# A change to a kernel

A Trainium2 kernel in raw Bass. Each change is traced through the code before it is run; then its result is given, and at the end why.

## The inputs

From the reference program:

~~~python
D_MODEL = 1024
BATCH = 1
SEQ = 256
DEPTH = 2
CHUNK = 64
QBLOCK = 128
HEAD_DIM = 64
N_GROUPS = 4
GROUP_HEADS = D_MODEL // (N_GROUPS * HEAD_DIM)
GROUP_WIDTH = GROUP_HEADS * HEAD_DIM
D_MIX = N_GROUPS * GROUP_WIDTH
IDX_HEADS = 8
IDX_DIM = 32
TOPK_MAX = 256
T5_BUCKETS = 32
T5_MAX_DIST = 128
Q_LORA = 192
KV_LORA = 128
MLA_NOPE = HEAD_DIM
MLA_ROPE = HEAD_DIM // 2
MLA_V = HEAD_DIM
ROPE_THETA = 10000.0
LEFT_CHUNKS = 8
MAX_REL = 256
N_EXPERTS = 64
TOP_K = 8
D_EXPERT = D_MODEL // 4
D_SHARED = D_EXPERT
ROUTED_SCALE = 2.5
ALPHA = (2 * DEPTH) ** 0.25
BETA = (8 * DEPTH) ** -0.25
LN_EPS = 1e-5
RMS_EPS = 1e-6
IN_SIZES = (3 * GROUP_WIDTH, GROUP_HEADS, 3 * GROUP_WIDTH, IDX_HEADS * IDX_DIM, IDX_DIM, IDX_HEADS,
            Q_LORA, KV_LORA, MLA_ROPE, 3 * GROUP_WIDTH)
IN_SPLITS = tuple(int(v) for v in np.cumsum(IN_SIZES)[:-1])
D_IN = sum(IN_SIZES)
kernel_name = 'hybrid_fox_dsa_mla_chunkband_moe_deepnorm'
_drawn_inputs = setup_inputs
def setup_inputs(seed: int = 0) -> dict:
    key = jax.random.key(seed)
    ks = jax.random.split(key, 20)
    def nrm(k, shape, scale):
        return jax.random.normal(k, shape, jnp.float32) * scale
    return {
        'x': nrm(ks[0], (BATCH, SEQ, D_MODEL), 1.0),
        'w_in': nrm(ks[1], (DEPTH, D_MODEL, D_IN), D_MODEL ** -0.5),
        'b_forget': jax.random.uniform(ks[2], (DEPTH, GROUP_HEADS), jnp.float32, 1.0, 4.0),
        'mla_q_norm': 1.0 + nrm(ks[3], (DEPTH, Q_LORA), 0.02),
        'mla_kv_norm': 1.0 + nrm(ks[4], (DEPTH, KV_LORA), 0.02),
        'w_mla_uq': nrm(ks[5], (DEPTH, Q_LORA, GROUP_HEADS * (MLA_NOPE + MLA_ROPE)), Q_LORA ** -0.5),
        'w_mla_ukv': nrm(ks[6], (DEPTH, KV_LORA, GROUP_HEADS * (MLA_NOPE + MLA_V)), KV_LORA ** -0.5),
        't5_rel_bias': nrm(ks[7], (T5_BUCKETS, GROUP_HEADS), 0.5),
        'chunk_rel_bias': nrm(ks[8], (DEPTH, GROUP_HEADS, 2 * MAX_REL + 1), 0.5),
        'w_out': nrm(ks[9], (DEPTH, D_MIX, D_MODEL), BETA * D_MIX ** -0.5),
        'ln1_g': 1.0 + nrm(ks[10], (DEPTH, D_MODEL), 0.02),
        'ln1_b': nrm(ks[11], (DEPTH, D_MODEL), 0.02),
        'w_router': nrm(ks[12], (DEPTH, D_MODEL, N_EXPERTS), D_MODEL ** -0.5),
        'router_bias': nrm(ks[13], (DEPTH, N_EXPERTS), 0.01),
        'w_exp_gu': nrm(ks[14], (DEPTH, N_EXPERTS, D_MODEL, 2 * D_EXPERT), D_MODEL ** -0.5),
        'w_exp_down': nrm(ks[15], (DEPTH, N_EXPERTS, D_EXPERT, D_MODEL), BETA * D_EXPERT ** -0.5),
        'w_sh_gu': nrm(ks[16], (DEPTH, D_MODEL, 2 * D_SHARED), D_MODEL ** -0.5),
        'w_sh_down': nrm(ks[17], (DEPTH, D_SHARED, D_MODEL), BETA * D_SHARED ** -0.5),
        'ln2_g': 1.0 + nrm(ks[18], (DEPTH, D_MODEL), 0.02),
        'ln2_b': nrm(ks[19], (DEPTH, D_MODEL), 0.02),
    }
def setup_inputs(seed=0):
    import zlib
    import numpy as np
    out = dict(_drawn_inputs(seed))
    spreads = {}
    factors = {'mla_q_norm': 8.0, 'mla_kv_norm': 8.0}
    for name, (base, spread) in spreads.items():
        noise = np.random.default_rng([zlib.crc32(name.encode()), seed]).standard_normal(out[name].shape)
        drawn = base * np.exp(spread * noise) if base else spread * noise
        out[name] = __import__('jax').numpy.asarray(drawn.astype(out[name].dtype))
    for name, factor in factors.items():
        out[name] = (out[name] * factor).astype(out[name].dtype)
    return out
~~~

## The kernel

This version passes the check below. Parts that the changes do not touch are left out, as marked.

~~~python
from contextlib import ExitStack
import concourse.bass as bass
from concourse import mybir
F32 = mybir.dt.float32
# ... lines 5 to 10 stand in the diff
P = 128
BIG = -1e30
# ... lines 13 to 17 left out
def build(nc, x, w_in, b_forget, mla_q_norm, mla_kv_norm, w_mla_uq, w_mla_ukv, t5_rel_bias,
          chunk_rel_bias, w_out, ln1_g, ln1_b, w_router, router_bias, w_exp_gu, w_exp_down,
          w_sh_gu, w_sh_down, ln2_g, ln2_b, rope_tab, t5_onehot, ones_row, out):
    _, SEQ, D = x.shape
    DEPTH = w_in.shape[0]
    NE, FF = w_exp_gu.shape[1], w_exp_down.shape[2]
    NT = SEQ // P
    KC = D // P
    FC = FF // P
# ... lines 27 to 56 left out
    NIT = NE // 4
    HALF = P // 2
# ... lines 59 to 69 left out
    B0, B1, A0, C10, C20, A1, C11, C21, BD, AD, C1D, C2D = range(U12)
# ... lines 71 to 76 left out
    with ctx:
        at = [nc.sbuf_base + (-nc.sbuf_base) % 64]
        def sb(name, shape, dt=F32, where=None):
            cur = at if where is None else where
            size = 4
            for n in shape[1:]:
                size *= n
            t = nc.alloc_sbuf_tensor_at(name, shape, dt, offset=cur[0])
            cur[0] += size + (-size) % 32
            return t
# ... lines 87 to 99 left out
        zeros = sb("zeros", [P, P], F32R)
        ones = sb("ones", [P, NE])
# ... lines 102 to 107 stand in the diff
        rank_at = sb("rank_at", [NE, NE])
        rope_base = [at[0]]
        silu = sb("silu", [P, FC, SEQ])
        gated = sb("gated", [P, FC, SEQ])
# ... lines 112 to 117 left out
        silu_b = sb("silu_b", [P, FF])
        silu_c = sb("silu_c", [P, FF])
        a_b = sb("a_b", [P, FF])
        a_c = sb("a_c", [P, FF])
# ... lines 122 to 141 left out
        mo = [shared_base + 4 * KB8]
# ... lines 143 to 148 left out
        at_b_lo = sb("at_b_lo", [P, FC, P], F32R, where=mo)
        at_c = sb("at_c", [P, FC, P], where=mo)
        o_c = sb("o_c", [P, D], where=list(mo))
        o_hi = sb("o_hi", [P, D], F32R, where=mo)
        o_lo = sb("o_lo", [P, D], F32R, where=mo)
# ... lines 154 to 164 stand in the diff
        token_c = sb("token_c", [P, 1], U32, where=mo)
# ... lines 166 to 172 stand in the diff
        key_row = sb("key_row", [NE, NE], where=mo)
        key_col = sb("key_col", [NE, 1], where=mo)
        rank = sb("rank", [NE, 1], where=mo)
        perm = sb("perm", [NE, NE], where=mo)
        o_b = sb("o_b", [P, D], where=list(mo))
# ... lines 178 to 238 left out
        ps = ctx.enter_context(nc.psum_tensor("ps", [P, 8, 512], F32))
        x_rows = nc.dram_tensor("x_by_token", (SEQ + 1, D), F32, kind="Internal").ap()
# ... lines 241 to 247 stand in the diff
        consts_built = sem("consts_built")
# ... lines 249 to 260 left out
        def layer_sem(name, n, start=0):
            s = sem(name)
            PER[s], START[s] = n, start
            return s
# ... lines 265 to 321 left out
        pool_turn = sem("pool_turn")
# ... lines 323 to 334 left out
        first_rows_ps = layer_sem("first_rows_ps", 1)
# ... lines 336 to 346 stand in the diff
        xc_ps = layer_sem("xc_ps", NIT)
        xb_hi_sb = layer_sem("xb_hi_sb", 2 * NIT)
        xc_sb = layer_sem("xc_sb", NIT)
# ... lines 350 to 357 stand in the diff
        c_ready = layer_sem("c_ready", NIT, 1)
# ... lines 359 to 371 left out
        spare_row_stored = sem("spare_row_stored")
# ... lines 373 to 383 left out
        def done(layer, s, k):
            return layer * PER[s] + k + START[s]
        def unit_loaded(layer, k, extra=0):
# ... lines 387 to 395 left out
        def read(sp, layer, k):
            if k < NIN:
                sp.wait_ge(job_ps, done(layer, job_ps, LAST_JOB[k] + 1))
            else:
                sp.wait_ge(outproj_ps, done(layer, outproj_ps, k - NIN + 2))
# ... lines 401 to 421 left out
        PLAN = [(g, place, t) for g, place in GROUPS for t in range(NT)]
# ... lines 423 to 433 left out
        def _(sp):
            for t in range(NT):
                sp.dma_start(x_tok[:, t, :], x[0, t * P:(t + 1) * P, :]).then_inc(x_loaded, 16)
            sp.dma_start(rope_cs[:], rope_tab.rearrange("(t p) a r -> p t a r", p=P)).then_inc(consts_loaded, 16)
            for layer in range(DEPTH):
                for k in range(NEXT):
                    if k == RING:
                        sp.wait_ge(x_next, done(layer, x_next, 0))
                        sp.wait_ge(t5_stored, 16)
                        sp.dma_start(t5_hankel[:], bass.AP(t5_dram.tensor, 0, [[1, P], [HANKEL, NH], [1, SEQ]]))\
                            .then_inc(params_loaded, 16)
                    if k < RING:
                        sp.wait_ge(unit_used, done(layer, unit_used, LAST_USES.index(slot(k)) - RING + 1))
                    else:
                        read(sp, layer, k - RING)
                    if k < NIN:
                        n = UNITS[k][1]
                        sp.dma_start(in_slot(k, n), w_in_unit(layer, k)).then_inc(raw_loaded[slot(k)], 16)
# ... lines 452 to 460 left out
                sp.wait_ge(outproj_ps, done(layer, outproj_ps, 2))
                sp.dma_start(sh_down[:].rearrange("p (c n) -> p c n", c=FC),
                             expert_sources(w_sh_gu[layer], w_sh_down[layer])[2]).then_inc(sh_down_loaded, 16)
                sp.wait_ge(x_mid, done(layer, x_mid, NT))
                sp.dma_start(ln_g[:], ln2_g[layer].partition_broadcast(P)).then_inc(ln2_loaded, 16)
                sp.dma_start(ln_b[:], ln2_b[layer].partition_broadcast(P)).then_inc(ln2_loaded, 16)
                def ranked_expert(it, c):
                    return sp.value_load(order[0:1, bass.ds(it * 4 + c, 1)], min_val=0, max_val=NE - 1)
                def load_piece(it, j, expert):
# ... lines 470 to 481 stand in the diff
                for j in range(RING):
                    if CLASS[j] not in expert:
                        expert[CLASS[j]] = ranked_expert(0, CLASS[j])
                    if j < 4:
                        read(sp, layer, NEXT + j - RING)
                    else:
# ... lines 488 to 494 stand in the diff
                    for j in range(RING, U12):
                        if CLASS[j] not in expert:
                            expert[CLASS[j]] = ranked_expert(it, CLASS[j])
# ... lines 498 to 504 stand in the diff
                    second_half(it, True)
                    expert = {}
                    for j in LAST_USES:
                        if CLASS[j] not in expert:
                            expert[CLASS[j]] = ranked_expert(it + 1, CLASS[j])
                        sp.wait_ge(unit_used, used(layer, it, j + RING))
                        load_piece(it + 1, j, expert)
                        if j == A0:
                            sp.wait_ge(a_ready, done(layer, a_ready, it + 2))
                            sp.sem_inc(order_turn, 1)
                            load_row_a(it + 1)
                second_half(NIT - 1, False)
            sp.wait_ge(x_next, done(DEPTH, x_next, 0))
            for t in range(NT):
                sp.dma_start(out[0, t * P:(t + 1) * P, :], x_tok[:, t, :]).then_inc(x_stored, 16)
            sp.wait_ge(x_stored, 16 * NT)
        @prog.gpsimd
        def _(pool):
# ... lines 523 to 527 left out
            pool.iota(token_row[:], [[1, SEQ]], base=-SEQ, channel_multiplier=0, allow_small_or_imprecise_dtypes=True)
            pool.iota(slot_col[:, 0:1], [[0, 1]], base=1, channel_multiplier=1, allow_small_or_imprecise_dtypes=True)
            for h in range(2):
                pool.drain()
                pool.iota(slot_col[HALF * h:HALF * (h + 1), 1:2], [[0, 1]], base=1, channel_multiplier=1,
                          allow_small_or_imprecise_dtypes=True)
# ... lines 534 to 539 stand in the diff
            for c, (base, step) in enumerate(((0, 1), (NIT, 1), (2 * NIT, 2), (2 * NIT + 1, 2))):
# ... lines 541 to 551 left out
            pool.sem_inc(o_b_free, START[o_b_free])
            pool.sem_inc(o_c_free, START[o_c_free])
            pool.wait_ge(zeros_ready, 1)
            pool.dma_start(x_rows[SEQ].rearrange("(p n) -> p n", n=P), zeros[0:D // P, :].bitcast(F32)).then_inc(spare_row_stored, 16)
            for table in range(2):
# ... lines 557 to 563 stand in the diff
                        full, hi, lo = half_of(k, half)
                        pool.wait_ge(w_hi_ready, done(layer, w_hi_ready, before + half + 1))
# ... lines 566 to 568 left out
                pool.sem_inc(pool_turn, 1)
# ... lines 570 to 576 left out
                for row in (0, P, TABLE, TABLE + P):
                    pool.dma_start(added_rows[row:row + P, :].rearrange("p (c n) -> p c n", n=P),
                                   zeros[:].bitcast(F32).unsqueeze(1).to_broadcast([P, KC, P])).then_inc(sums_cleared, 16)
# ... lines 580 to 582 left out
                for t in range(NT):
                    pool.wait_ge(x_mid, done(layer, x_mid, t + 1))
                    pool.sem_inc(pool_turn, 1)
                    pool.dma_start(x_rows[t * P:(t + 1) * P, :], x_tok[:, t, :]).then_inc(x_rows_stored, 16)
                pool.wait_ge(x_rows_stored, done(layer, x_rows_stored, 16 * NT))
# ... lines 588 to 601 stand in the diff
                    pool.sem_inc(pool_turn, 1)
                    pool.indirect_dma_start(added_rows, bass.IndirectOffsetOnAxis(ap=token_out[:, 0:1], axis=0), o_b[:], None,
                                            compute_op=ALU.add).then_inc(o_b_added, 16)
                    pool.wait_ge(o_b_added, done(layer, o_b_added, it * 16 + 16))
                    pool.sem_inc(o_b_free, 1)
                    pool.wait_ge(c_out_hi_sb, done(layer, c_out_hi_sb, it * 2 + 2))
                    pool.sem_inc(pool_turn, 1)
                    pool.indirect_dma_start(added_rows, bass.IndirectOffsetOnAxis(ap=token_out_c[:, 0:1], axis=0), o_c[:], None,
                                            compute_op=ALU.add).then_inc(o_c_added, 16)
                    pool.wait_ge(o_c_added, done(layer, o_c_added, it * 16 + 16))
                    pool.sem_inc(o_c_free, 1)
# ... lines 613 to 615 left out
                pool.sem_inc(pool_turn, 1)
                pool.dma_start(xg_b[:], added_rows[TABLE:TABLE + P, :]).then_inc(sums_loaded, 16)
                pool.wait_ge(xc_ps, done(layer, xc_ps, NIT))
                pool.sem_inc(pool_turn, 1)
                pool.dma_start(xg_c[:], added_rows[TABLE + P:TABLE + 2 * P, :]).then_inc(sums_loaded, 16)
                pool.wait_ge(sums_loaded, done(layer, sums_loaded, 32 * NT))
                pool.sem_inc(pool_turn, 1)
        @prog.tensor
        def _(pe):
# ... lines 625 to 638 left out
            def three(o, layer, k, token, feature, n, transposed, first):
                wh, wl = high_part(k), in_slot(k, width(k), raw_r)
                for c in range(KC):
                    if first and c % 4 == 0:
                        pe.wait_ge(w_lo_ready, done(layer, w_lo_ready, 2 * SPLIT.index(k) + c // 4 + 1))
# ... lines 644 to 668 left out
            for s in (unit_used, b_t_ps):
                pe.sem_inc(s, START[s])
            for layer in range(DEPTH):
# ... lines 672 to 770 left out
                def out_part(t, chunks, units, first=False, final=False):
                    for u in units:
                        if t == 0 and first:
                            pe.wait_ge(w_lo_ready, done(layer, w_lo_ready, 2 * SPLIT.index(NIN + u) + 2))
# ... lines 775 to 916 left out
                nc.tensor.matmul(ps[:, 2, 0:NE], number[:], perm[:], start=True, stop=True).then_inc(order_ps, 1)
# ... lines 918 to 921 left out
                pe.wait_ge(pos_ready, done(layer, pos_ready, 1))
# ... lines 923 to 931 stand in the diff
                pe.wait_ge(first_rows_sb, done(layer, first_rows_sb, 1))
                pe.sem_inc(rank_turn, 1)
                nc.tensor.matmul(ps[0:NE, 2, :], perm[:], both, start=True, stop=True).then_inc(ranked_ps, 1)
                for b in range(2 * NT):
                    nc.tensor.matmul(ps[:, 4 + b, :], zeros[:], x_hi[:, 0:2, :], start=True, stop=False, skip_group_check=True)
                pe.wait_ge(a_ready, done(layer, a_ready, 1))
# ... lines 938 to 942 left out
                pe.wait_ge(ranked_sb, done(layer, ranked_sb, 1))
# ... lines 944 to 948 left out
                def step(it, final):
# ... lines 950 to 971 left out
                    def pair_piece(u, pair):
                        for j in pair:
                            pe.wait_ge(*piece_loaded(layer, it, j))
                        for i in range(4):
                            c = 4 * u + i
                            for h, j in enumerate(pair):
                                last = nc.tensor.matmul(ps[HALF * h:HALF * (h + 1), 3, :], xc[:, c, HALF * h:HALF * (h + 1)],
                                                        piece_slot(j % RING, u)[:, i, :], start=(c == 0), stop=(c == KC - 1))
                                if i == 3:
                                    last.then_inc(unit_used, 1)
# ... lines 982 to 988 stand in the diff
                    for half in range(2):
                        for c in range(FC):
                            for k, (a, b) in enumerate(((at_b_hi, hi), (at_b_lo, hi), (at_b_hi, lo))):
                                last = nc.tensor.matmul(ps[:, half, :], a[:, c, :], b[:, c, half * 512:(half + 1) * 512],
                                                        start=(c == 0 and k == 0), stop=(c == FC - 1 and k == 2))
                        last.then_inc((b_half_ps, unit_used)[half], 1)
                    pe.wait_ge(c_ready, done(layer, c_ready, it + 1))
                    for c in range(FC):
# ... lines 997 to 1002 stand in the diff
                    for j in (C1D, C2D):
                        pe.wait_ge(*piece_loaded(layer, it, j))
                    for half in range(2):
                        for c in range(FC):
                            for h, j in enumerate((C1D, C2D)):
                                last = nc.tensor.matmul(ps[HALF * h:HALF * (h + 1), 2 + half, :], at_c[:, c, HALF * h:HALF * (h + 1)],
                                                        piece_slot(j % RING, 2)[:, c, half * 512:(half + 1) * 512],
                                                        start=(c == 0), stop=(c == FC - 1))
                                if half == 1 and c == FC - 1:
                                    last.then_inc(unit_used, 1)
# ... lines 1013 to 1025 stand in the diff
                            last = dense_down(1, *weights(AD), (half,))
                            if half == 1:
                                last.then_inc(unit_used, 1)
                            scatter(place_c, 1, (half,)).then_inc(moe_done, 1)
# ... lines 1030 to 1042 left out
        def _(act):
# ... lines 1044 to 1046 left out
            nc.scalar.copy(t5_row[:], ps[0:NH, 7, 0:HANKEL]).then_inc(t5_sb, 1)
            act.wait_ge(t5_sb, 1)
            act.dma_start(t5_dram, t5_row[:]).then_inc(t5_stored, 16)
            for layer in range(DEPTH):
                def split_pre(k, halves=range(2)):
                    s, n = unit_loaded(layer, k)
                    act.wait_ge(s, n)
                    for half in halves:
                        full, hi, _ = half_of(k, half)
                        nc.scalar.copy(hi, full).then_inc(w_hi_ready, 1)
                for b in range(4):
                    act.wait_ge(xt_ps, done(layer, xt_ps, b + 1))
                    nc.scalar.copy(x_hi[:, 2 * b:2 * b + 2, :].rearrange("p c t -> p (c t)"), ps[:, b, :]).then_inc(xt_hi_sb, 1)
                split_pre(1)
                act.wait_ge(x_next, done(layer, x_next, 0))
                REL = chunk_rel_bias.shape[2]
                first = REL // 2 - (P - 1)
# ... lines 1064 to 1086 left out
                def exps(g, t):
                    i = plan(g, t)
                    act.wait_ge(max_ready, done(layer, max_ready, i + 1))
                    for h in range(NH):
                        row = probs[:, i % 2, h, 0:P * (t + 1)]
                        last = nc.scalar.activation(row, row, ACT.Exp, bias=neg_max[:, i % 2, h:h + 1],
                                                    accum_out=row_sum[:, i % 2, h:h + 1])
# ... lines 1094 to 1102 left out
                def mixed_high(g, t):
                    i = plan(g, t)
                    place = PLAN[i][1]
# ... lines 1106 to 1108 left out
                def column_job(j, dst, scale=None):
                    o = bank(j)
                    if scale is None:
                        nc.scalar.copy(dst.rearrange("p a t -> p (a t)"), o).then_inc(job_sb, 1)
                    else:
                        nc.scalar.mul(dst.rearrange("p a t -> p (a t)"), o, scale).then_inc(job_sb, 1)
                def shared_hi(u):
# ... lines 1116 to 1121 left out
                    nc.scalar.copy(w_hi[u][:], src).then_inc(hi_done, 1)
# ... lines 1123 to 1126 left out
                nc.scalar.copy(ik_rows[:], o[:, :, 0:IDM].unsqueeze(2).to_broadcast([P, NT, 4, IDM])).then_inc(ik_rows_sb, 1)
                split_pre(3)
                nc.scalar.mul(iw[:], o[:, :, IDM:IDM + IH], float(IH ** -0.5 * IDM ** -0.5))
                nc.scalar.copy(cq_tok[:], o[:, :, IDM + IH:IDM + IH + QL]).then_inc(job_sb, 1)
                act.wait_ge(ik_ps, done(layer, ik_ps, 1))
                nc.scalar.copy(ik_t[:], ps[:, 4, 0:SEQ]).then_inc(ik_sb, 1)
# ... lines 1133 to 1137 left out
                nc.scalar.copy(ckv_tok[:], o).then_inc(job_sb, 1)
# ... lines 1139 to 1145 left out
                for t in range(NT):
# ... lines 1147 to 1150 left out
                    nc.scalar.copy(f_tok[:, t, :], o[:, GW:GW + NH]).then_inc(job_sb, 1)
# ... lines 1152 to 1179 left out
                nc.scalar.copy(v_tok["mla"][:].rearrange("p t n -> p (t n)"), ps[:, 2, :]).then_inc(mla_v_sb, 1)
# ... lines 1181 to 1235 left out
                for b in range(4):
                    act.wait_ge(xt2_ps, done(layer, xt2_ps, b + 1))
                    nc.scalar.copy(x_hi[:, 2 * b:2 * b + 2, :].rearrange("p c t -> p (c t)"), ps[:, 4 + b, :]).then_inc(x_hi_sb, 1)
# ... lines 1239 to 1245 left out
                def silu_dense(n):
                    act.wait_ge(a_ready, done(layer, a_ready, n))
                    nc.scalar.activation(silu[:].rearrange("p c t -> p (c t)"), ps[:, 0, :], ACT.Silu).then_inc(silu_a_done, 1)
# ... lines 1249 to 1256 left out
                for t in range(NT):
# ... lines 1258 to 1269 stand in the diff
                def gathered_b(it, bank):
                    act.wait_ge(xb_ps, done(layer, xb_ps, it + 1))
                    for half in range(2):
                        nc.scalar.copy(xb_hi[:, 4 * half:4 * half + 4, :].rearrange("p c s -> p (c s)"), ps[:, bank + half, :])\
                            .then_inc(xb_hi_sb, 1)
                def gathered_c(it, bank):
                    act.wait_ge(xc_ps, done(layer, xc_ps, it + 1))
# ... lines 1277 to 1285 left out
                def step(it, final):
                    act.wait_ge(unit_used, used(layer, it, B1))
                    act.wait_ge(b_ready, done(layer, b_ready, it))
                    nc.scalar.activation(silu_b[:], ps[:, 2, 0:FF], ACT.Silu).then_inc(silu_b_done, 1)
                    high(it, A1)
                    act.wait_ge(b_t_ps, done(layer, b_t_ps, it + 1))
                    nc.scalar.copy(at_b_hi[:].rearrange("p c s -> p (c s)"), ps[:, 2, 0:FF]).then_inc(b_t_hi_sb, 1)
# ... lines 1293 to 1298 left out
                    nc.scalar.activation(silu_c[:], ps[:, 3, 0:FF], ACT.Silu).then_inc(silu_c_done, 1)
                    act.wait_ge(b_half_ps, done(layer, b_half_ps, it + 1))
                    act.wait_ge(o_c_free, done(layer, o_c_free, it))
                    if final:
                        nc.scalar.copy(o_hi[:, 0:512], ps[:, 0, :]).then_inc(b_out_hi_sb, 1)
                        act.wait_ge(unit_used, used(layer, it, BD))
                        nc.scalar.copy(o_hi[:, 512:D], ps[:, 1, :]).then_inc(b_out_hi_sb, 1)
                    else:
                        act.wait_ge(o_b_free, done(layer, o_b_free, it))
                        nc.scalar.copy(o_b[:, 0:512], ps[:, 0, :])
                        act.wait_ge(unit_used, used(layer, it, BD))
                        nc.scalar.copy(o_b[:, 512:D], ps[:, 1, :]).then_inc(o_b_ready, 1)
                    act.wait_ge(c_t_ps, done(layer, c_t_ps, it + 1))
# ... lines 1312 to 1318 stand in the diff
                    o = o_hi if final else o_c
                    nc.scalar.copy(o[:, 0:512], ps[:, 2, :]).then_inc(c_out_hi_sb, 1)
                    act.wait_ge(unit_used, used(layer, it, C2D))
# ... lines 1322 to 1327 stand in the diff
                with act.Fori(0, NIT - 1) as it:
# ... lines 1329 to 1334 left out
        def _(dve):
            nc.vector.memset(zeros[:].bitcast(F32), 0.0).then_inc(zeros_ready, 1)
            dve.wait_ge(consts_built, 6)
            def layer_norm(layer, t, bank, signal, roots, ready, scale):
# ... lines 1339 to 1348 left out
                nc.vector.tensor_scalar(rstd[:, t, :], mean_var[:, t, 1:2], LN_EPS, None, ALU.add).then_inc(var_ready, 1)
# ... lines 1350 to 1353 left out
                nc.vector.scalar_tensor_tensor(xt, xt, rstd[:, t, :], ln_b[:], ALU.mult, ALU.add).then_inc(signal, 1)
            for s in (a_ready, b_ready, c_ready, x_next):
                dve.sem_inc(s, START[s])
            for layer in range(DEPTH):
# ... lines 1358 to 1406 left out
                nc.vector.tensor_scalar(f_abs[:], f_abs[:], 1.0, None, ALU.add).then_inc(f_one_ready, 1)
                mark_top(1, 2)
                dve.wait_ge(f_log_ready, done(layer, f_log_ready, 1))
                nc.vector.tensor_tensor_scan(decay[:], f_abs[:], f_neg[:], 0.0, ALU.add, ALU.subtract).then_inc(decay_ready, 1)
# ... lines 1411 to 1465 left out
                def normalize(g, t):
# ... lines 1467 to 1471 left out
                    nc.vector.tensor_tensor(pr, pr, row_inv[:, i % 2, :].unsqueeze(2).to_broadcast([P, NH, P * (t + 1)]),
                                            ALU.mult).then_inc(probs_ready, 1)
# ... lines 1474 to 1534 left out
                nc.vector.tensor_scalar(biased[:], biased[:], TAKEN, None, ALU.is_equal).then_inc(mask_ready, 1)
# ... lines 1536 to 1544 left out
                nc.vector.tensor_scalar(perm[:], rank_at[:], rank[:], None, ALU.is_equal).then_inc(perm_ready, 1)
# ... lines 1546 to 1558 left out
                nc.vector.tensor_tensor_scan(count_t[:], mask_t[:], mask_t[:], 0.0, ALU.add, ALU.max)
                dve.drain()
                nc.vector.tensor_tensor(by_expert[:, 1, :], count_t[:], mask_t[:], ALU.mult).then_inc(pos_ready, 1)
# ... lines 1562 to 1578 stand in the diff
                dve.wait_ge(unit_used, done(layer, unit_used, 2))
                nc.vector.tensor_tensor(gated[:], up, silu[:], ALU.mult)
# ... lines 1581 to 1586 left out
                def gathered_lo(it, bank):
                    for half in range(2):
                        dve.wait_ge(xb_hi_sb, done(layer, xb_hi_sb, it * 2 + (half + 1)))
                        part = xb_lo[:, 4 * half:4 * half + 4, :].rearrange("p c s -> p (c s)")
                        nc.vector.tensor_tensor(part, ps[:, bank + half, :],
                                                xb_hi[:, 4 * half:4 * half + 4, :].rearrange("p c s -> p (c s)"), ALU.subtract)\
                            .then_inc(xb_lo_sb, 1)
                low(0, B0)
# ... lines 1595 to 1605 stand in the diff
                    nc.vector.scalar_tensor_tensor(index[:], spare[:, i:i + 1], base, token[:, i:i + 1], ALU.add, ALU.add)
                def out_lo(ready, sb_done, n, bank):
                    for half in range(2):
                        part = slice(half * 512, (half + 1) * 512)
                        dve.wait_ge(ready, done(layer, ready, n + (half + 1)))
# ... lines 1611 to 1626 stand in the diff
                    nc.vector.tensor_tensor(at_b_lo[:].rearrange("p c s -> p (c s)"), ps[:, 2, 0:FF],
                                            at_b_hi[:].rearrange("p c s -> p (c s)"), ALU.subtract).then_inc(b_t_sb, 1)
                    if not final:
# ... lines 1630 to 1632 left out
                        dve.wait_ge(row_b_loaded, done(layer, row_b_loaded, it * 16 + 16))
                        dve.wait_ge(row_c_loaded, done(layer, row_c_loaded, it * 32 + 32))
                        tokens()
# ... lines 1636 to 1642 stand in the diff
                    dense_gated(it + 1)
                    low(it, AD)
                    if final:
                        dve.wait_ge(sums_loaded, done(layer, sums_loaded, 32 * NT))
# ... lines 1647 to 1653 stand in the diff
                        dve.drain()
                        for t, sums in enumerate((xg_b, xg_c)):
                            nc.vector.tensor_tensor(x_tok[:, t, :], x_tok[:, t, :], sums[:], ALU.add)
# ... lines 1657 to 1664 stand in the diff
                step(NIT - 1, True)
# ... lines 1666 to 1707 left out
~~~

## The check

Each version is built for the chip and then run in the instruction-level simulator with its race detector on. The run must end, and the outputs must be finite and agree with the reference within bounds. A version can fail by a data race, a semaphore race, a deadlock, NaN or inf, wrong values, a read of memory that it has not written, or a refusal by the build. The simulator fills memory that was never written with NaN and refuses most reads of bytes that still belong to an earlier tile.

## Change 1, to the kernel above

~~~diff
--- before.py
+++ after.py
@@ -5,6 +5,7 @@
 F32R = mybir.dt.float32r
 I32 = mybir.dt.int32
 U32 = mybir.dt.uint32
+U8 = mybir.dt.uint8
 ALU = mybir.AluOpType
 ACT = mybir.ActivationFunctionType
 AX_X = mybir.AxisListType.X
@@ -102,6 +103,7 @@
         token_row = sb("token_row", [P, SEQ])
         slot_col = sb("slot_col", [P, 2])
         table_col = sb("table_col", [P, 1])
+        first_gate = sb("first_gate", [P, 2])
         tie_row = sb("tie_row", [NE, NE])
         tie_col = sb("tie_col", [NE, 1])
         number = sb("number", [NE, P])
@@ -154,11 +156,13 @@
         place_b = sb("place_b", [P, SEQ], F32R, where=mo)
         place_c = sb("place_c", [P, SEQ], F32R, where=mo)
         row_a = sb("row_a", [P, SEQ], where=mo)
-        row_b = sb("row_b", [P, 2, SEQ], where=mo)
-        row_c = sb("row_c", [P, 2, SEQ], where=mo)
-        gate_b = sb("gate_b", [P, 1], where=mo)
-        gate_c = sb("gate_c", [P, 1], where=mo)
-        picked = sb("picked", [P, 2, SEQ], where=mo)
+        row_b = sb("row_b", [P, SEQ], U8, where=mo)
+        row_c = sb("row_c", [P, SEQ], U8, where=mo)
+        gate_in = sb("gate_in", [P, 2], where=mo)
+        gate = sb("gate", [P, 2], where=mo)
+        gate_at_b = sb("gate_at_b", [P, 1], U32, where=mo)
+        gate_at_c = sb("gate_at_c", [P, 1], U32, where=mo)
+        gate_base = sb("gate_base", [P, 2], where=mo)
         found = sb("found", [P, 2, SEQ], where=mo)
         token = sb("token", [P, 2], where=mo)
         token_b = sb("token_b", [P, 1], U32, where=mo)
@@ -166,7 +170,8 @@
         token_out = sb("token_out", [P, 1], U32, where=mo)
         token_out_c = sb("token_out_c", [P, 1], U32, where=mo)
         spare = sb("spare", [P, 2], where=mo)
-        ranked = sb("ranked", [NE, 2, SEQ], where=mo)
+        ranked = sb("ranked", [NE, SEQ], where=mo)
+        ranked_place = sb("ranked_place", [NE, SEQ], U8, where=mo)
         by_expert = sb("by_expert", [NE, 2, SEQ], where=mo)
         mask_t = sb("mask_t", [NE, SEQ], where=mo)
         count_t = sb("count_t", [NE, SEQ], where=mo)
@@ -241,7 +246,8 @@
         TABLE = SEQ + 1 + P
         added_rows = nc.dram_tensor("sums_by_token", (2 * TABLE, D), F32, kind="Internal").ap()
         t5_dram = nc.dram_tensor("t5_by_distance", (NH, HANKEL), F32, kind="Internal").ap()
-        ranked_dram = nc.dram_tensor("gates_by_rank", (NE, 2, SEQ), F32, kind="Internal").ap()
+        ranked_dram = nc.dram_tensor("gates_by_rank", ((NE + 1) * SEQ, 1), F32, kind="Internal").ap()
+        place_dram = nc.dram_tensor("places_by_rank", (NE, SEQ), U8, kind="Internal").ap()
         x_loaded = sem("x_loaded")
         consts_loaded = sem("consts_loaded")
         pool_step = sem("pool_step")
@@ -336,11 +342,13 @@
         first_rows_sb = layer_sem("first_rows_sb", 1)
         ranked_ps = layer_sem("ranked_ps", 1)
         ranked_sb = layer_sem("ranked_sb", 1)
-        ranked_stored = layer_sem("ranked_stored", 16)
+        ranked_stored = layer_sem("ranked_stored", 32)
         row_a_loaded = layer_sem("row_a_loaded", 16 * NIT)
         row_b_loaded = layer_sem("row_b_loaded", 16 * (NIT - 1))
         row_c_loaded = layer_sem("row_c_loaded", 32 * (NIT - 1))
         token_ready = layer_sem("token_ready", NIT)
+        gate_loaded = layer_sem("gate_loaded", 32 * NIT)
+        up_read = layer_sem("up_read", NIT)
         xg_b_loaded = layer_sem("xg_b_loaded", 16 * NIT)
         xg_c_loaded = layer_sem("xg_c_loaded", 16 * NIT)
         xb_ps = layer_sem("xb_ps", NIT)
@@ -350,8 +358,8 @@
         xb_lo_sb = layer_sem("xb_lo_sb", 2 * NIT)
         silu_a_done = layer_sem("silu_a_done", 1 + NIT)
         a_ready = layer_sem("a_ready", 1 + NIT, 1)
-        place_b_ready = layer_sem("place_b_ready", NIT)
-        place_c_ready = layer_sem("place_c_ready", NIT)
+        place_b_ready = layer_sem("place_b_ready", 1)
+        place_c_ready = layer_sem("place_c_ready", 1)
         silu_b_done = layer_sem("silu_b_done", NIT)
         silu_c_done = layer_sem("silu_c_done", NIT)
         b_ready = layer_sem("b_ready", NIT, 1)
@@ -470,12 +478,13 @@
                     e = expert[CLASS[j]]
                     sp.dma_start(piece_slot(j % RING, PIECE[j]), expert_sources(w_exp_gu[layer, e], w_exp_down[layer, e])[PIECE[j]])\
                         .then_inc(raw_loaded[j % RING], 16)
+                gate_rows = ranked_dram.rearrange("(r t) a -> r (t a)", t=SEQ)
                 def load_row_a(it):
-                    sp.dma_start(row_a[:], ranked_dram[it * 4, 0].partition_broadcast(P)).then_inc(row_a_loaded, 16)
+                    sp.dma_start(row_a[:], gate_rows[it * 4].partition_broadcast(P)).then_inc(row_a_loaded, 16)
                 def load_rows_bc(it):
-                    sp.dma_start(row_b[:], ranked_dram[it * 4 + 1].partition_broadcast(P)).then_inc(row_b_loaded, 16)
-                    sp.dma_start(row_c[0:HALF], ranked_dram[it * 4 + 2].partition_broadcast(HALF)).then_inc(row_c_loaded, 16)
-                    sp.dma_start(row_c[HALF:P], ranked_dram[it * 4 + 3].partition_broadcast(HALF)).then_inc(row_c_loaded, 16)
+                    sp.dma_start(row_b[:], place_dram[it * 4 + 1].partition_broadcast(P)).then_inc(row_b_loaded, 16)
+                    sp.dma_start(row_c[0:HALF], place_dram[it * 4 + 2].partition_broadcast(HALF)).then_inc(row_c_loaded, 16)
+                    sp.dma_start(row_c[HALF:P], place_dram[it * 4 + 3].partition_broadcast(HALF)).then_inc(row_c_loaded, 16)
                 sp.wait_ge(order_ready, done(layer, order_ready, 1))
                 sp.sem_inc(order_turn, 1)
                 expert = {}
@@ -488,7 +497,7 @@
                         sp.wait_ge(unit_used, done(layer, unit_used, j - 3))
                     load_piece(0, j, expert)
                     if j == A0:
-                        sp.wait_ge(ranked_stored, done(layer, ranked_stored, 16))
+                        sp.wait_ge(ranked_stored, done(layer, ranked_stored, 32))
                         load_row_a(0)
                 def second_half(it, more):
                     expert = {}
@@ -498,7 +507,7 @@
                         sp.wait_ge(unit_used, used(layer, it, j - RING))
                         load_piece(it, j, expert)
                         if j == C11 and more:
-                            sp.wait_ge(place_c_ready, done(layer, place_c_ready, it + 1))
+                            sp.wait_ge(token_ready, done(layer, token_ready, it + 1))
                             sp.sem_inc(order_turn, 1)
                             load_rows_bc(it + 1)
                 with sp.Fori(0, NIT - 1) as it:
@@ -534,6 +543,11 @@
             pool.memset(table_col[0:HALF], float(SEQ))
             pool.memset(table_col[HALF:P], float(SEQ + TABLE))
             pool.drain()
+            pool.memset(first_gate[:, 0:1], float(2 * SEQ))
+            for h in range(2):
+                pool.drain()
+                pool.memset(first_gate[HALF * h:HALF * (h + 1), 1:2], float((3 + h) * SEQ))
+            pool.drain()
             pool.iota(tie_row[:], [[-1, NE]], base=NE - 1, channel_multiplier=0, allow_small_or_imprecise_dtypes=True)
             pool.iota(tie_col[:], [[0, 1]], base=NE - 1, channel_multiplier=-1, allow_small_or_imprecise_dtypes=True)
             pool.iota(number[:], [[0, P]], base=0, channel_multiplier=1, allow_small_or_imprecise_dtypes=True)
@@ -557,7 +571,9 @@
                 row = table * TABLE + SEQ + 1
                 pool.dma_start(added_rows[row:row + P, :].rearrange("p (c n) -> p c n", n=P),
                                zeros[:].bitcast(F32).unsqueeze(1).to_broadcast([P, KC, P])).then_inc(spare_row_stored, 16)
-            pool.wait_ge(spare_row_stored, 48)
+            pool.dma_start(ranked_dram[NE * SEQ:(NE + 1) * SEQ].rearrange("(p n) a -> p (n a)", p=P), zeros[:, 0:SEQ // P].bitcast(F32))\
+                .then_inc(spare_row_stored, 16)
+            pool.wait_ge(spare_row_stored, 64)
             for layer in range(DEPTH):
                 def split_lo(k, before):
                     for half in range(2):
@@ -588,14 +604,20 @@
                 pool.sem_inc(pool_turn, 1)
                 pool.wait_ge(sums_cleared, done(layer, sums_cleared, 32 * NT))
                 pool.sem_inc(pool_turn, 1)
-                def gather(it):
+                def gather(it, first=False):
                     pool.wait_ge(token_ready, done(layer, token_ready, it + 1))
                     pool.sem_inc(pool_turn, 1)
                     pool.indirect_dma_start(xg_b[:], None, x_rows, bass.IndirectOffsetOnAxis(ap=token_b[:, 0:1], axis=0))\
                         .then_inc(xg_b_loaded, 16)
                     pool.indirect_dma_start(xg_c[:], None, x_rows, bass.IndirectOffsetOnAxis(ap=token_c[:, 0:1], axis=0))\
                         .then_inc(xg_c_loaded, 16)
-                gather(0)
+                    if first:
+                        pool.wait_ge(ranked_stored, done(layer, ranked_stored, 32))
+                        pool.sem_inc(pool_turn, 1)
+                    for col, index in enumerate((gate_at_b, gate_at_c)):
+                        pool.indirect_dma_start(gate_in[:, col:col + 1], None, ranked_dram, bass.IndirectOffsetOnAxis(ap=index[:, 0:1], axis=0))\
+                            .then_inc(gate_loaded, 16)
+                gather(0, True)
                 with pool.Fori(0, NIT - 1) as it:
                     gather(it + 1)
                     pool.wait_ge(o_b_ready, done(layer, o_b_ready, it + 1))
@@ -923,9 +945,10 @@
                 pe.wait_ge(gates_t_sb, done(layer, gates_t_sb, 1))
                 pe.wait_ge(order_ready, done(layer, order_ready, 1))
                 both = by_expert[:].rearrange("p a t -> p (a t)")
-                nc.tensor.matmul(ps[:, 3, :], perm[:, 1:2].to_broadcast([NE, P]), both, start=True, stop=True)
+                position = by_expert[:, 1, :]
+                nc.tensor.matmul(ps[:, 3, 0:SEQ], perm[:, 1:2].to_broadcast([NE, P]), position, start=True, stop=True)
                 for h in range(2):
-                    last = nc.tensor.matmul(ps[HALF * h:HALF * (h + 1), 2, :], perm[:, 2 + h:3 + h].to_broadcast([NE, HALF]), both,
+                    last = nc.tensor.matmul(ps[HALF * h:HALF * (h + 1), 2, 0:SEQ], perm[:, 2 + h:3 + h].to_broadcast([NE, HALF]), position,
                                             start=True, stop=True)
                 last.then_inc(first_rows_ps, 1)
                 shared_gate_up(3, (1,))
@@ -982,7 +1005,8 @@
                     pair_piece(0, (C10, C20))
                     dense_piece(1, A1)
                     pair_piece(1, (C11, C21))
-                    pe.wait_ge(a_ready, done(layer, a_ready, it + 2))
+                    pe.wait_ge(silu_a_done, done(layer, silu_a_done, it + 2))
+                    pe.wait_ge(up_read, done(layer, up_read, it + 1))
                     pe.wait_ge(b_t_sb, done(layer, b_t_sb, it + 1))
                     pe.wait_ge(split_done, cast(layer, split_done, it, BD))
                     hi, lo = weights(BD)
@@ -997,6 +1021,7 @@
                         last = nc.tensor.transpose(ps[:, 2, c * P:(c + 1) * P], a_c[:, c * P:(c + 1) * P], ident[:])
                     last.then_inc(c_t_ps, 1)
                     pe.wait_ge(split_done, cast(layer, split_done, it, AD))
+                    pe.wait_ge(a_ready, done(layer, a_ready, it + 2))
                     if not final:
                         dense_down(0, *weights(AD))
                     pe.wait_ge(c_t_sb, done(layer, c_t_sb, it + 1))
@@ -1013,13 +1038,13 @@
                         if half == 0:
                             last.then_inc(c_half_ps, 1)
                     if final:
-                        pe.wait_ge(place_b_ready, done(layer, place_b_ready, it + 1))
+                        pe.wait_ge(place_b_ready, done(layer, place_b_ready, 1))
                         pe.wait_ge(b_out_sb, done(layer, b_out_sb, 2))
                         for t in range(NT):
                             last = scatter(place_b, t)
                         last.then_inc(b_added, 1)
                         dense_down(0, *weights(AD))
-                        pe.wait_ge(place_c_ready, done(layer, place_c_ready, it + 1))
+                        pe.wait_ge(place_c_ready, done(layer, place_c_ready, 1))
                         pe.wait_ge(c_out_sb, done(layer, c_out_sb, 2))
                         scatter(place_c, 0).then_inc(tile0_done, 1)
                         for half in range(2):
@@ -1258,12 +1283,14 @@
                     last = nc.scalar.copy(by_expert[:, 0, t * P:(t + 1) * P], ps[t * NE:(t + 1) * NE, 3, SEQ:SEQ + P])
                 last.then_inc(gates_t_sb, 1)
                 act.wait_ge(first_rows_ps, done(layer, first_rows_ps, 1))
-                nc.scalar.copy(row_b[:].rearrange("p a t -> p (a t)"), ps[:, 3, :])
-                nc.scalar.copy(row_c[:].rearrange("p a t -> p (a t)"), ps[:, 2, :]).then_inc(first_rows_sb, 1)
+                nc.scalar.copy(row_b[:], ps[:, 3, 0:SEQ])
+                nc.scalar.copy(row_c[:], ps[:, 2, 0:SEQ]).then_inc(first_rows_sb, 1)
                 act.wait_ge(ranked_ps, done(layer, ranked_ps, 1))
-                nc.scalar.copy(ranked[:].rearrange("p a t -> p (a t)"), ps[0:NE, 2, :]).then_inc(ranked_sb, 1)
+                nc.scalar.copy(ranked[:], ps[0:NE, 2, 0:SEQ])
+                nc.scalar.copy(ranked_place[:], ps[0:NE, 2, SEQ:2 * SEQ]).then_inc(ranked_sb, 1)
                 act.wait_ge(ranked_sb, done(layer, ranked_sb, 1))
-                act.dma_start(ranked_dram, ranked[:]).then_inc(ranked_stored, 16)
+                act.dma_start(ranked_dram[0:NE * SEQ].rearrange("(r t) a -> r (t a)", t=SEQ), ranked[:]).then_inc(ranked_stored, 16)
+                act.dma_start(place_dram, ranked_place[:]).then_inc(ranked_stored, 16)
                 def high(it, j):
                     act.wait_ge(*piece_loaded(layer, it, j))
                     nc.scalar.copy(w_hi[CAST[j] % 3][:], raw[:, j % RING, 0:UNIT_F]).then_inc(hi_done, 1)
@@ -1312,7 +1339,6 @@
                     nc.scalar.copy(at_c[:].rearrange("p c s -> p (c s)"), ps[:, 2, 0:FF]).then_inc(c_t_sb, 1)
                     if not final:
                         high(it + 1, B0)
-                        high(it + 1, B1)
                     act.wait_ge(c_half_ps, done(layer, c_half_ps, it + 1))
                     if final:
                         act.wait_ge(b_added, done(layer, b_added, 1))
@@ -1322,6 +1348,7 @@
                     nc.scalar.copy(o[:, 512:D], ps[:, 3, :]).then_inc(c_out_hi_sb, 1)
                     if not final:
                         gathered_b(it + 1, 0)
+                        high(it + 1, B1)
                         act.wait_ge(unit_used, used(layer, it, AD))
                         high(it + 1, A0)
                         gathered_c(it + 1, 0)
@@ -1562,17 +1589,20 @@
                 shared_lo(2)
                 def tokens():
                     for i, row in enumerate((row_b, row_c)):
-                        nc.vector.scalar_tensor_tensor(found[:, i, :], row[:, 1, :], slot_col[:, i:i + 1], token_row[:],
+                        nc.vector.scalar_tensor_tensor(found[:, i, :], row[:], slot_col[:, i:i + 1], token_row[:],
                                                        ALU.is_equal, ALU.mult, accum_out=token[:, i:i + 1])
                     dve.drain()
                     nc.vector.tensor_scalar(token_b[:], token[:, 0:1], float(SEQ), None, ALU.add)
-                    nc.vector.tensor_scalar(token_c[:], token[:, 1:2], float(SEQ), None, ALU.add).then_inc(token_ready, 1)
+                    nc.vector.tensor_scalar(token_c[:], token[:, 1:2], float(SEQ), None, ALU.add)
+                    nc.vector.tensor_tensor(gate_at_b[:], token[:, 0:1], gate_base[:, 0:1], ALU.add)
+                    nc.vector.tensor_tensor(gate_at_c[:], token[:, 1:2], gate_base[:, 1:2], ALU.add).then_inc(token_ready, 1)
                 def dense_gated(n):
                     dve.drain()
                     nc.vector.tensor_copy(a_hi[:], gated[:])
                     dve.drain()
                     nc.vector.tensor_tensor(a_lo[:], gated[:], a_hi[:], ALU.subtract).then_inc(a_ready, 1)
                 up = ps[:, 1, :].rearrange("p (c t) -> p c t", c=FC)
+                nc.vector.tensor_copy(gate_base[:], first_gate[:])
                 dve.wait_ge(first_rows_sb, done(layer, first_rows_sb, 1))
                 tokens()
                 dve.wait_ge(silu_a_done, done(layer, silu_a_done, 1))
@@ -1595,11 +1625,6 @@
                 low(0, B1)
                 gathered_lo(0, 2)
                 low(0, A0)
-                def places(place, row, gate, col, one_hot):
-                    if one_hot:
-                        nc.vector.tensor_scalar(place[:], row[:, 1, :], slot_col[:, col:col + 1], None, ALU.is_equal)
-                    return nc.vector.scalar_tensor_tensor(picked[:, col, :], row[:, 1, :], slot_col[:, col:col + 1], row[:, 0, :],
-                                                          ALU.is_equal, ALU.mult, accum_out=gate[:])
                 def out_row(index, i, base):
                     nc.vector.tensor_scalar(spare[:, i:i + 1], token[:, i:i + 1], 0.0, slot_col[:, 0:1], ALU.is_equal, ALU.mult)
                     dve.drain()
@@ -1611,16 +1636,19 @@
                         nc.vector.tensor_tensor(o_lo[:, part], ps[:, bank + half, :], o_hi[:, part], ALU.subtract)\
                             .then_inc(sb_done, 1)
                 def step(it, final):
-                    places(place_b, row_b, gate_b, 0, final).then_inc(place_b_ready, 1)
-                    if not final:
+                    if final:
+                        nc.vector.tensor_scalar(place_b[:], row_b[:], slot_col[:, 0:1], None, ALU.is_equal).then_inc(place_b_ready, 1)
+                        nc.vector.tensor_scalar(place_c[:], row_c[:], slot_col[:, 1:2], None, ALU.is_equal).then_inc(place_c_ready, 1)
+                    else:
                         dve.wait_ge(o_b_free, done(layer, o_b_free, it))
                         out_row(token_out, 0, float(SEQ))
-                    dve.wait_ge(xc_ps, done(layer, xc_ps, it + 1))
-                    places(place_c, row_c, gate_c, 1, final).then_inc(place_c_ready, 1)
+                        nc.vector.tensor_scalar(gate_base[:], gate_base[:], float(4 * SEQ), None, ALU.add)
+                    dve.wait_ge(gate_loaded, done(layer, gate_loaded, it * 32 + 32))
+                    nc.vector.tensor_copy(gate[:], gate_in[:])
                     dve.drain()
                     dve.wait_ge(silu_b_done, done(layer, silu_b_done, it + 1))
                     dve.wait_ge(b_t_ps, done(layer, b_t_ps, it))
-                    nc.vector.scalar_tensor_tensor(a_b[:], silu_b[:], gate_b[:], ps[:, 2, FF:2 * FF], ALU.mult, ALU.mult)\
+                    nc.vector.scalar_tensor_tensor(a_b[:], silu_b[:], gate[:, 0:1], ps[:, 2, FF:2 * FF], ALU.mult, ALU.mult)\
                         .then_inc(b_ready, 1)
                     low(it, A1)
                     dve.wait_ge(b_t_hi_sb, done(layer, b_t_hi_sb, it + 1))
@@ -1636,7 +1664,8 @@
                     low(it, BD)
                     dve.wait_ge(row_a_loaded, done(layer, row_a_loaded, it * 16 + 16))
                     dve.wait_ge(unit_used, used(layer, it, A1))
-                    nc.vector.tensor_tensor(gated[:], up, row_a[:].unsqueeze(1).to_broadcast([P, FC, SEQ]), ALU.mult)
+                    nc.vector.tensor_tensor(gated[:], up, row_a[:].unsqueeze(1).to_broadcast([P, FC, SEQ]), ALU.mult)\
+                        .then_inc(up_read, 1)
                     dve.drain()
                     dve.wait_ge(silu_a_done, done(layer, silu_a_done, it + 2))
                     nc.vector.tensor_tensor(gated[:], gated[:], silu[:], ALU.mult)
@@ -1647,7 +1676,7 @@
                         for t in range(NT):
                             nc.vector.scalar_tensor_tensor(x_tok[:, t, :], x_tok[:, t, :], ALPHA, added[:, t, :], ALU.mult, ALU.add)
                     dve.wait_ge(silu_c_done, done(layer, silu_c_done, it + 1))
-                    nc.vector.scalar_tensor_tensor(a_c[:], silu_c[:], gate_c[:], ps[:, 3, FF:2 * FF], ALU.mult, ALU.mult)\
+                    nc.vector.scalar_tensor_tensor(a_c[:], silu_c[:], gate[:, 1:2], ps[:, 3, FF:2 * FF], ALU.mult, ALU.mult)\
                         .then_inc(c_ready, 1)
                     if final:
                         out_lo(b_out_hi_sb, b_out_sb, 0, 0)
@@ -1657,8 +1686,8 @@
                         out_lo(c_out_hi_sb, c_out_sb, it * 2, 2)
                     else:
                         low(it + 1, B0)
+                        gathered_lo(it + 1, 0)
                         low(it + 1, B1)
-                        gathered_lo(it + 1, 0)
                         low(it + 1, A0)
                 with dve.Fori(0, NIT - 1) as it:
                     step(it, False)
~~~

### Trace

1. Hunks in order.
 - `U8` is added. `first_gate` [P,2] joins the constants.
 - In `mo`, `row_b`/`row_c` become [P,SEQ] U8. `gate_b`, `gate_c` and `picked` go; `gate_in`, `gate`, `gate_at_b/c` and `gate_base` come. `ranked` halves and `ranked_place` U8 comes.
 - `ranked_dram` becomes ((NE+1)*SEQ,1). `place_dram` is new.
 - `ranked_stored` is 32 per layer, `gate_loaded` 32*NIT, `up_read` NIT, `place_*_ready` 1.
 - SP: new row sources; rows b and c wait on `token_ready`.
 - Pool: `first_gate` memsets, a zero tail row, two gate gathers per step.
 - PE: first-row matmuls are 256 wide; the `a_ready` wait moves past the BD product and the c transpose, replaced by `silu_a_done` and `up_read`.
 - ACT: narrower copies, two stores, `high(it+1,B1)` after `gathered_b`.
 - DVE: index arithmetic, no per-step `places`, gate copy, `up_read`, `gathered_lo` before `low(B1)`.

2. Space. `sb` starts with `size = 4` whatever the dtype, so a U8 row of 256 takes 1024 bytes. `mo` changes by -1024 -1024 -2048 for `row_b`, `row_c`, `picked`; `ranked` plus `ranked_place` equals the old `ranked`; five 32-byte cells replace two (+96). The net is -4000. The main region grows by 32 bytes. Names after the change therefore move down; which earlier-phase buffers lie under them is in left-out lines.

3. Are the gate indices right? `token_row` holds t-256, so `token` is t-256 for a filled slot and 0 for an empty one. `first_gate` column 0 is 512: 512+t-256 = 256+t, row 1, token t. Column 1 is 768 on partitions 0-63, giving row 2, and 1024 on 64-127, giving row 3. Each non-final step adds 1024 before `tokens()`, so trip 0 prepares rows 5, 6, 7. At the last set 15 additions have been made: bases 15872, 16128, 16384, giving rows 61, 62, 63. These match `it*4+1`, `+2`, `+3`.

4. What does an empty slot fetch? It fetches the base itself: row 2, token 0 on the first trip, a finite real gate that need not be zero. Its x row is `token_b` = SEQ, and `x_rows[SEQ]` is stored as zeros, so silu(0)*gate*0 is 0. At the end the largest empty index is 16384 = NE*SEQ, inside 16640 rows and filled by the new store of `zeros[:, 0:2]`, p=128 and n=2. Pool waits 64 = 16*4 on `spare_row_stored` before any layer. In bounds and written.

5. Does the first gate gather read DRAM before the store? ACT issues two DMAs, 16 each, after `ranked_sb`; `gather(0, True)` waits 32 on `ranked_stored`, as SP does before `load_row_a(0)`. PER is 32, so layer 1 waits 64. The full count covers both stores, so SP's later `place_dram` reads are covered too.

6. Can DMA traffic on `gate_in` overlap the copy? DVE waits `gate_loaded` at it*32+32, the full sum of both gathers, then copies to `gate`. The next gather waits `token_ready` it+2, raised by `tokens()` later in the same DVE step. So the copy precedes the next write, and next-trip increments cannot fill the present wait. `gate_at_b/c` are rewritten only in `tokens()`, after that wait. Readers of `gate` follow a `dve.drain()`.

7. The removed `dve.wait_ge(xc_ps, ...)`: does it leave `token_c` rewritten while `xg_c`'s gather still reads it? DVE still waits `silu_b_done` it+1 ahead of `tokens()`. On ACT, `gathered_c(it+1, 0)` ends the previous step and waits `xc_ps` before that silu. So for it>=1 the xc transpose, hence the gather, is behind DVE. For trip 0 the opening `gathered_c` call is left out; its position is not printed.

8. Same-engine hazards in DVE. `gate_base` is copied from `first_gate`; `tokens()` drains before the adds. The in-place add in the step is followed by `dve.drain()` before the next use. Pool's memsets of `first_gate` are drained, and DVE waits `consts_built` 6, whose last increments stand in left-out lines after them.

9. Are `row_b`/`row_c` overwritten while read? SP waits `token_ready` it+1, raised after both reads in `tokens()` for that trip. The only other readers are the one-hots in the final step, for the set loaded at it = NIT-2; `more` is False at the end, so nothing overwrites them. DVE's `tokens()` waits `row_b_loaded` it*16+16 and `row_c_loaded` it*32+32, matching one and two DMAs.

10. U8 values: positions are small integers, about 32 per expert on average, and above 255 only if an expert took all 256 tokens. fp32 holds them exactly. Per the Trainium skill's VectorE page the engine computes in fp32 and converts integer operands; `slot_col` is fp32. The U32 sums stay below 16640. ScalarE reads PSUM and writes U8 only to SBUF, so the narrow PSUM write rule is untouched.

11. PE's moved wait. The BD product writes banks 0 and 1. Bank 0's reader is `silu_dense`: count it+2 is the shared one plus it+1 steps. Bank 1's reader is the `up` product, now `.then_inc(up_read, 1)`, awaited at it+1; PER NIT equals one per step. The later multiply touches only `gated` and `silu`, both SBUF. `at_b_*` are under `b_t_sb`. Does any AD product run before `a_hi`/`a_lo`? The `a_ready` it+2 wait stands before `if not final` and before every `dense_down`. Closed in both branches.

12. Could those waits cycle? `up_read` needs `row_a_loaded` and `unit_used` through A1, and PE has issued A1 before waiting. `silu_a_done` needs the earlier `a_ready`. DVE reaches the row loads through `token_ready` of an earlier set. No wait points forward.

13. ACT reorder. `high` calls stay B0, B1, A0, so `hi_done` counts hold. w_hi slots by thirds: B1 reuses BD's, already awaited through `used(layer, it, BD)`. `gathered_b` now precedes B1; DVE mirrors it with `gathered_lo` before `low(B1)`. A cycle would need PE to demand B1's split before `xb_ps`; B0 and B1 consume the xb data, so they come after. The exact PE lines are left out.

14. Narrow first rows: the matmuls write `ps[:, 3, 0:SEQ]` and `ps[..., 2, 0:SEQ]`, and ACT reads exactly those. `ranked_ps` still uses `both`, 512 columns: gates in 0:256, places in 256:512, read so by the two copies. Final `place_*_ready` rises once per layer, matching PER 1.

15. Weighing: no fault is met in the printed lines. The riskiest new access is the gather into `gate_in` with indices in `gate_at_b/c`; `dve.wait_ge(gate_loaded, done(layer, gate_loaded, it * 32 + 32))` together with the later `token_ready` closes it. Remaining risk is the shifted `mo` overlay and unseen lines. The forecast is a pass.

Verdict before the run: it passes the check (chance of passing: 83 in 100).

### Result

The version passed the check. It also gave the right result on a Trainium2 chip.

## Why change 1 passed

A near version failed with a data race:

~~~text
RaceCondition: Serialization hazard (Pool instruction with Q7 core 0 writing SBUF partitions 64-79 then Pool instruction with Q7 core 4 writing SBUF partitions 64-79): the earlier instruction is Pool instruction #16 and engine Pool is only synchronized with Pool instructions through #13 when the current instruction issues; two Q7 cores both reading, or both writing, the same 16 SBUF partitions at the same time can corrupt data and hang the Pool engine (seen on trn2 hardware). Make the Pool engine wait for the earlier instruction's completion before it issues the current one.
Earlier instruction:
[cut]
~~~

From that version to this one:

~~~diff
--- before.py
+++ after.py
@@ -543,6 +543,8 @@
             pool.memset(table_col[0:HALF], float(SEQ))
             pool.memset(table_col[HALF:P], float(SEQ + TABLE))
+            pool.drain()
             pool.memset(first_gate[:, 0:1], float(2 * SEQ))
             for h in range(2):
+                pool.drain()
                 pool.memset(first_gate[HALF * h:HALF * (h + 1), 1:2], float((3 + h) * SEQ))
             pool.drain()
@@ -1595,5 +1597,4 @@
                     nc.vector.tensor_tensor(gate_at_b[:], token[:, 0:1], gate_base[:, 0:1], ALU.add)
                     nc.vector.tensor_tensor(gate_at_c[:], token[:, 1:2], gate_base[:, 1:2], ALU.add).then_inc(token_ready, 1)
-                    nc.vector.tensor_scalar(gate_base[:], gate_base[:], float(4 * SEQ), None, ALU.add)
                 def dense_gated(n):
                     dve.drain()
@@ -1642,4 +1643,5 @@
                         dve.wait_ge(o_b_free, done(layer, o_b_free, it))
                         out_row(token_out, 0, float(SEQ))
+                        nc.vector.tensor_scalar(gate_base[:], gate_base[:], float(4 * SEQ), None, ALU.add)
                     dve.wait_ge(gate_loaded, done(layer, gate_loaded, it * 32 + 32))
                     nc.vector.tensor_copy(gate[:], gate_in[:])
~~~

The riskiest spot is the building of `first_gate` on Pool. The passing kernel already ends `table_col` with a memset on `table_col[HALF:P]`. The change adds a memset on `first_gate[:, 0:1]`, then one on each half.

In a Pool compute instruction the Q7 cores count from the operand's start partition. A [HALF:P] operand gives partitions 64-79 to core 0; a full operand gives them to core 4. Two cores writing those partitions at once is the hazard, even for different tensors. The rule is the message's. The GPSIMD page supplies the missing order: a core may start the next Pool instruction while others still work on the last.

The near version lacked two drains. Its message has core 0 then core 4 on 64-79. That fits `table_col[HALF:P]` followed by `first_gate[:, 0:1]`, likely that pair, since no operands are named. Here `pool.drain()` separates them. The drains inside the h loop cover the step from the full column to the half that starts at HALF; from half to half, and from the last half to `tie_row` (partitions 0-63), no partitions overlap. Before the change, the drain after `table_col` stood between that memset and `tie_row`; the near version put its new memset ahead of it.

The moved `gate_base` add is not what this message concerns.

The trace in hindsight. The forecast was right. The result rested on step 8, which gives the deciding place one clause, "Pool's memsets of `first_gate` are drained"; it never asks which core serves partitions 64-79, nor looks back to `table_col[HALF:P]`. Step 4 names only the b base, row 2; the c bases are rows 3 and 4 on the first trip. The recounts hold: net -4000 bytes, bases 15872, 16128 and 16384, waits of 64 and 32. Step 13 rested on an unprinted `CAST` order and unprinted PE lines; step 7 left the opening `gathered_c` open, and step 2 the `mo` overlay. The pass settles these for the simulator's check; the chip run gave the right result.

To carry over. When a Pool memset or iota is added beside others, compare the start partitions of neighbouring operands, even on different tensors: where they differ and their partitions overlap, a drain or completion wait must stand between them.
